# A change to a kernel

A Trainium2 kernel in raw Bass. Each change is traced through the code before it is run; then its result is given, and at the end why.

## The inputs

From the reference program:

~~~python
D_MODEL = 1024
BATCH = 1
SEQ = 256
DEPTH = 2
DEC_BATCH = 1
DEC_SEQ = 256
PAST_LEN = 128
N_EVEN = (DEPTH + 1) // 2
N_ODD = DEPTH // 2
EPS = 1e-6
SSD_HEADS = 16
SSD_HEAD_DIM = 64
SSD_INNER = SSD_HEADS * SSD_HEAD_DIM
SSD_GROUPS = 2
SSD_HPG = SSD_HEADS // SSD_GROUPS
SSD_STATE = 128
SSD_CONV = 3
SSD_CHUNK = 128
SSD_CONV_DIM = SSD_INNER + 2 * SSD_GROUPS * SSD_STATE
MLA_HEADS = 8
MLA_Q_LORA = 256
MLA_KV_LORA = 128
MLA_NOPE = 128
MLA_ROPE = 64
MLA_V = 128
MLA_QBLOCK = 128
ROPE_THETA = 10000.0
EVEN_IN = SSD_INNER + SSD_CONV_DIM + 2 * SSD_HEADS + MLA_Q_LORA + MLA_KV_LORA + MLA_ROPE
EVEN_MIX = SSD_INNER + MLA_HEADS * MLA_V
GLA_HEADS = 4
GLA_KEY = D_MODEL // 2
GLA_VAL = D_MODEL
GLA_HK = GLA_KEY // GLA_HEADS
GLA_HV = GLA_VAL // GLA_HEADS
GLA_GATE_RANK = 16
GLA_GATE_NORM = 16.0
GLA_CHUNK = 64
ODD_IN = 2 * GLA_KEY + 2 * GLA_VAL + 2 * GLA_GATE_RANK
D_FF = 2816
FFN_CONV = 3
kernel_name = 'hybrid_ssd_mla_gla_encoder'
~~~

The reference program's inputs, by name, type and shape:

~~~text
x_prompt: float32 [1, 256, 1024]
x_sample: float32 [1, 256, 1024]
hyb_w_in: float32 [1, 1024, 3040]
ssd_conv_w: float32 [1, 3, 1536]
ssd_conv_b: float32 [1, 1536]
ssd_a_log: float32 [1, 2, 16]
ssd_dt_bias: float32 [1, 2, 16]
ssd_d: float32 [1, 16]
ssd_norm_w: float32 [1, 1024]
mla_q_norm_w: float32 [1, 256]
mla_w_qb: float32 [1, 256, 1536]
mla_kv_norm_w: float32 [1, 128]
mla_w_kvb: float32 [1, 128, 2048]
hyb_w_out: float32 [1, 2048, 1024]
gla_w_in: float32 [1, 1024, 3104]
gla_w_gk2: float32 [1, 2, 16, 512]
gla_b_gk: float32 [1, 2, 512]
gla_norm_w: float32 [1, 256]
gla_w_out: float32 [1, 1024, 1024]
ffn_w_in: float32 [2, 1024, 5632]
ffn_conv_w: float32 [2, 3, 5632]
ffn_conv_b: float32 [2, 5632]
ffn_w_out: float32 [2, 2816, 1024]
norm_w: float32 [2, 4, 1024]
~~~

## The kernel

This version passes the check below. Parts that the changes do not touch are left out, as marked.

~~~python
# ... lines 1 to 3 stand in the diff
from concourse import mybir
F32, F32R = mybir.dt.float32, mybir.dt.float32r
ACT, ALU, AX = mybir.ActivationFunctionType, mybir.AluOpType, mybir.AxisListType
P = 128
D = 1024
KD = D // P
SEQ, NREQ = 256, 2
T = SEQ * NREQ
NBLK = T // P
# ... lines 13 to 15 left out
QLORA, NOPE, ROPE, MHEADS = 256, 128, 64, 8
QSCALE = float(NOPE + ROPE) ** -0.5
GLA_HEADS, CH = 4, 64
# ... lines 19 to 24 stand in the diff
          ("gin", 25, (KD,)), ("gout", 8, (KD,)), ("fin1", 2 * FF, (KD,)), ("fout1", 24, FOUT_PARTS)]
BASE, BLOCKS, _at = {}, [], 0
for _n, _c, _k in STREAM:
    BASE[_n] = _at
# ... lines 29 to 36 left out
    slot, after, loads, split_at = [], [], [], {}
# ... lines 38 to 52 left out
SLOT, AFTER, LOADS, SPLIT_AT = _slots()
# ... lines 54 to 57 left out
PAIRS = KD // 2
TURN = {0: 2, 1: 3, 2: 2, 3: 4}
GROUPED = {2: 4}
# ... lines 61 to 67 stand in the diff
CCOLS = {"ident": 0, "never": 128, "seldup": 384, "selrot": 512}
NCONST = 640
NEVER = -2.0 ** 30
def build_program(nc, x_in, w_stream, w_gk, params, consts, rope, glac, out):
    ctx = ExitStack()
    with ctx:
        sems = {}
        def sem(name):
            if name not in sems:
                sems[name] = ctx.enter_context(nc.semaphore(name))
            return sems[name]
        def sb(name, cols, dtype=F32, stack=ctx, parts=P):
            return stack.enter_context(nc.sbuf_tensor(name, [parts, cols], dtype))
        xres = sb("xres", KD * T)
        raw, wlo, whi = [], [], []
# ... lines 83 to 91 left out
        ubuf = [sb(f"ubuf{i}", T) for i in range(2)]
        with ExitStack() as s:
            xtok_late = sb("xtok1", NBLK * T, F32, s)
# ... lines 95 to 100 stand in the diff
        ones = sb("ones", SEQ)
        small = sb("small", 16)
        with ExitStack() as s:
            xw_hi = sb("xw_hi", KD * T, F32R, s)
            xw_lo = sb("xw_lo", KD * T, F32R, s)
# ... lines 106 to 109 left out
        with ExitStack() as s:
            sb("to_xw_chunk_4", 4 * T, F32, s)
            gsq = [sb(f"gsq{i}", T, F32, s) for i in range(4)]
            sb("to_att", 4 * T, F32, s)
            att = [sb(f"att{i}", NREQ * 2 * SEQ, F32, s) for i in range(2)]
        sb("xw_region", 2 * KD * T)
        with ExitStack() as s:
# ... lines 117 to 120 left out
            cosin = sb("cosin", 2 * T, F32, s)
            cst = sb("cst", NCONST - P, F32, s)
# ... lines 123 to 163 left out
            for i in range(SLOTS, MORE_SLOTS):
                slot(i, s)
# ... lines 166 to 171 stand in the diff
                with ExitStack() as q2:
                    wgk = sb("wgk", 2 * 4 * P, F32, q2)
                    lr = sb("lr", T, F32, q2)
                vtok = sb("vtok", NBLK * D, F32, q)
                lr_r = sb("lr_r", T, F32R, q)
                gl = sb("gl", 2 * GLA_HEADS * T, F32, q)
# ... lines 178 to 180 left out
                with ExitStack() as q2:
                    qx = [sb(f"qx{i}", NREQ * P, F32, q2) for i in range(2)]
                    sb("to_vtok", 4 * P, F32, q2)
                wgk_r = sb("wgk_r", 2 * 4 * P, F32R, q)
# ... lines 185 to 193 stand in the diff
        def ck(t, c, n=1):
            return t[:, bass.ds(c * T, n * T)]
        def ckr(t, c, r, n=1):
            return t[:].rearrange("p (c r s) -> p c r s", r=NREQ, s=SEQ)[:, c:c + n, r]
        def of_request(t, r, n=SEQ):
            return t[:, r * n:(r + 1) * n]
        def prm(name, c=0):
            return par[:, bass.ds(PCOLS[name] + c, 1)]
        def con(name, n=P):
            return cst[:, CCOLS[name] - P:CCOLS[name] - P + n]
        def req(ap):
            return ap.rearrange("p (r s) -> p r s", r=NREQ)
# ... lines 206 to 221 left out
        w_hi, w_lo, mm = sem("w_hi"), sem("w_lo"), sem("mm_block")
        def turns(eng, t0, t1, body):
            for t in range(t0, t1):
                body(t, t)
# ... lines 226 to 230 left out
                sp.wait_ge(sem("gla_s"), 2 * GLA_HEADS)
# ... lines 232 to 244 left out
        def his(act, at):
            for f in SPLIT_AT.get(at, ()):
                hi(act, f)
# ... lines 248 to 468 left out
        def dve_res(dve, k, m_tile):
# ... lines 470 to 490 left out
            def add(r, i):
# ... lines 492 to 512 left out
        def dve_res_low(dve, k, r, c):
            dve.wait_ge(sem("res_hi"), of("res_hi", k) + r * KD + c + 1)
            nc.vector.scalar_tensor_tensor(out=ckr(xw_lo, c, r)[:, 0], in0=ckr(xres, c, r)[:, 0],
# ... lines 516 to 522 stand in the diff
            nc.vector.tensor_tensor(wgk_r[low, :], wgk[low, :], wgk_r[low, :].bitcast(F32), ALU.subtract).then_inc(
                sem("gate_w"), 1)
        def dve_res_rstd(dve, k, sqx):
            for r in range(NREQ):
                dve.wait_ge(sem("res_sq"), of("res_sq", k) + (r + 1) * PAIRS)
                nc.vector.tensor_reduce(of_request(sqacc, r),
                                        sqx[:].rearrange("p (c r s) -> p r s c", c=KD, r=NREQ)[:, r], AX.X,
                                        ALU.add).then_inc(sem("res_red"), 1)
            dve.wait_ge(sem("res_sd"), of("res_sd", k) + 1)
            nc.vector.reciprocal(small[:, 12:16], small[:, 12:16]).then_inc(sem("res_rs"), 1)
# ... lines 533 to 535 left out
        def act_start(act):
            hi(act, 0)
            act.wait_ge(sem("par_in"), 16)
            for r in range(NREQ):
                for c in range(KD):
                    if c % 2 == 0:
                        act.wait_ge(sem(f"x_in{r * PAIRS + c // 2}"), 16)
                    nc.scalar.activation(ckr(xw_hi, c, r)[:, 0], ckr(xres, c, r)[:, 0], ACT.Copy,
                                         scale=prm("norm", x_norm(-1) + c)).then_inc(sem("res_hi"), 1)
# ... lines 545 to 640 left out
        def pe_hin(pe):
            base = BASE["hin"]
            pe_start(pe, [hbank(j) for j in range(3)])
            def block(j):
                if j == 22:
                    pe.wait_ge(sem("cb_set"), NBLK)
                elif j == 23:
                    pe.wait_ge(sem("hin_u"), 22)
                elif 5 <= j <= 20:
                    pe.wait_ge(sem("hin_u"), j - 2)
                product(pe, base + j, hbank(j)[:], xw_hi, xw_lo,
                        beside={1: lambda: pe_res_sums(pe, -1), 6: lambda: pe_res_spread(pe, -1)} if j == 3 else None)
# ... lines 653 to 659 stand in the diff
            for j in range(2 * SIDE, 24):
                block(j)
                if 0 <= j - TURN0 < NBLK:
# ... lines 663 to 669 left out
        def act_hin(act):
            base = BASE["hin"]
            def conv(t, ft):
                for u in range(2):
# ... lines 674 to 677 left out
                    nc.scalar.activation(cbuf[u][:], ubuf[u][:], ACT.Identity, bias=prm("cb", c),
                                         scale=prm("cw", 12 + c)).then_inc(sem("hin_mid"), 1)
# ... lines 680 to 726 left out
        def dve_hin(dve):
# ... lines 728 to 733 left out
            def first(u):
                dve.wait_ge(mm, base + 2 * CONV0 + u + 1)
                scaled(dve, ubuf[u][:], hbank(2 * CONV0 + u)).then_inc(sem("hin_u"), 1)
            dve_dt(dve, first)
            def conv(t, ft):
                for u in range(2):
                    c = 2 * t + u - 4
                    if c >= 2:
                        dve.wait_ge(mm, base + 2 * t + u + 1)
                        dve.wait_ge(sem("hin_taps"), 2 * c - 2)
                        scaled(dve, ubuf[u][:], hbank(2 * t + u)).then_inc(sem("hin_u"), 1)
                for u in range(2):
                    c = 2 * t + u - 4
                    dve_taps(dve, ubuf[u], cbuf[u], "cw", 12, c, "hin_mid", "hin_taps", c)
# ... lines 748 to 754 stand in the diff
                dve.wait_ge(mm, base + j + 1)
                if j < 2 * Z0 + 2:
# ... lines 757 to 759 left out
                scaled(dve, ubuf[u][:], hbank(j)).then_inc(sem("hin_u"), 1)
# ... lines 761 to 782 left out
        def act_dt(act):
            act.wait_ge(sem("hin_u"), 1)
            nc.scalar.activation(cbuf[2][0:64, :], mq[0:64, 0:T], ACT.Abs,
                                 bias=prm("dtb")[0:64]).then_inc(sem("dt_act"), 1)
# ... lines 787 to 855 left out
        def dve_dt_by_token(dve):
            dve.wait_ge(sem("dt_T"), 1)
# ... lines 858 to 864 stand in the diff
            nc.scalar.activation(never_r[:], con("never", 2 * P), ACT.Copy).then_inc(sem("picks"), 1)
# ... lines 866 to 1101 left out
        def act_mla_deviation(act):
            act.wait_ge(sem("dt_dve"), 12)
            for i, n in enumerate((P, QLORA)):
                act.wait_ge(sem("mla_ss"), i + 1)
                nc.scalar.activation(cbuf[2 + i][:], bank[6 + i][:], ACT.Sqrt, bias=prm("eps"),
                                     scale=1.0 / n).then_inc(sem("mla_sd"), 1)
# ... lines 1108 to 1121 left out
        def act_mla_prep(act):
            act.wait_ge(sem("mla_n"), 3)
            act.wait_ge(sem("ssd_y"), 8)
            for i in range(2):
                nc.scalar.activation(ck(qn_hi, i), ck(mq, 2 + i), ACT.Copy, scale=prm("qn", i)).then_inc(
                    sem("mla_hi"), 1)
            act.wait_ge(sem("ssd_y"), 12)
            nc.scalar.activation(ckv_hi[:], ck(mq, 1), ACT.Copy, scale=prm("kvn")).then_inc(sem("mla_hi"), 1)
        def dve_mla_low(dve):
            for i, (dst, src, w) in enumerate(((ck(qn_lo, 0), ck(qn_hi, 0), prm("qn", 0)),
# ... lines 1132 to 1134 left out
                nc.vector.scalar_tensor_tensor(out=dst, in0=ck(mq, 1 + (i + 1) % 3), scalar=w, in1=src.bitcast(F32),
                                               op0=ALU.mult, op1=ALU.subtract).then_inc(sem("mla_lo"), 1)
        def pe_mla_prep(pe):
            pe.wait_ge(sem("ssd_both"), HEADS - 1)
# ... lines 1139 to 1145 stand in the diff
                                        ALU.mult).then_inc(sem("mla_kd"), 1)
        def dve_mla_prep(dve):
            dve.wait_ge(sem("mla_kd"), 2)
            dve.wait_ge(sem("ssd_y"), 16)
            nc.vector.tensor_tensor(kre[:], kr_part[0][:], kr_part[1][:], ALU.add).then_inc(sem("mla_kd"), 1)
# ... lines 1151 to 1160 left out
        def pe_mla(pe):
# ... lines 1162 to 1164 left out
            def queries(i, u):
# ... lines 1166 to 1246 left out
            def values(n, frees=False):
                i, u = n // 2, n % 2
                pe.wait_ge(sem("mla_act"), made(i, 4))
                if n >= 2:
                    pe.wait_ge(sem("mla_olo"), n - 1)
                for r in range(NREQ):
                    pe.wait_ge(sem("mla_pT_dve" if r else "mla_pT_act"), n + 1)
                    for kb in range(2):
                        at = (2 * r + kb) * 2 * P + u * P
                        last = nc.tensor.matmul(bank[6 + u][:, r * SEQ:(r + 1) * SEQ], vp[i % 2][:, at:at + P],
                                                probT[:, r * T + kb * SEQ:r * T + (kb + 1) * SEQ],
                                                start=kb == 0, stop=kb == 1)
                        if frees and r == 0 and kb == 0:
                            last.then_inc(mm, 1)
                last.then_inc(sem("mla_o"), 1)
# ... lines 1262 to 1317 left out
            def outs(n):
                act.wait_ge(sem("mla_o"), n + 1)
                nc.scalar.activation(ck(co_hi, n), bank[6 + n % 2][:], ACT.Copy).then_inc(sem("mla_ohi"), 1)
# ... lines 1321 to 1355 left out
        def dve_mla(dve):
# ... lines 1357 to 1387 left out
            def outs(n):
                dve.wait_ge(sem("mla_ohi"), n + 1)
                nc.vector.tensor_tensor(ck(co_lo, n), bank[6 + n % 2][:], ck(co_hi, n).bitcast(F32),
                                        ALU.subtract).then_inc(sem("mla_olo"), 1)
# ... lines 1392 to 1415 left out
            turned(MHEADS - 1)
            outs(MHEADS - 1)
# ... lines 1418 to 1431 stand in the diff
            def gate(t):
                if t:
                    pe.wait_ge(sem("gate_min"), t)
                else:
                    pe.wait_ge(sem("gate_w"), 2)
# ... lines 1437 to 1467 stand in the diff
                if t:
                    his(act, base + 2 * t + 1)
                act.wait_ge(sem("gate_mm"), t + 1)
                if ft:
                    act.wait_ge(sem("gate_act"), 3 * t)
                nc.scalar.activation(cbuf[0][:], bank[4][:], ACT.Abs, bias=prm("bgk", t)).then_inc(sem("gate_act"), 1)
                act.wait_ge(sem("gate_act"), 3 * t + 1)
                nc.scalar.activation(cbuf[0][:], cbuf[0][:], ACT.Exp, scale=-1.0).then_inc(sem("gate_act"), 1)
                act.wait_ge(sem("gate_act"), 3 * t + 2)
                if ft:
# ... lines 1478 to 1499 stand in the diff
            return gl[:, t * T:(t + 1) * T].rearrange("p (c x) -> p c x", x=CH)
        def dve_from_middle(dve, t):
            d = t // GLA_HEADS
            at, last = slice(t * NREQ * NCH, (t + 1) * NREQ * NCH), 0 if d else CH - 1
            dve.wait_ge(sem("gate_scan"), t + 1)
            nc.vector.tensor_copy(ends[:, at].unsqueeze(2), chunks_of(t)[:, :, last:last + 1]).then_inc(
                sem("gate_ends"), 1)
            dve.wait_ge(sem("gate_ends"), t + 1)
            early = chunks_of(t)[:, d::2]
            nc.vector.tensor_tensor(early, early, ends[:, at][:, d::2].unsqueeze(2).broadcast_to([P, NREQ * NCH // 2, CH]),
                                    ALU.subtract).then_inc(sem("gate_mid"), 1)
        def dve_carries(dve):
            dve.wait_ge(sem("gate_ends"), G0)
            by_chunk = ends[:].rearrange("p (i c) -> p i c", c=NCH)
            nc.vector.tensor_tensor(carry[:].unsqueeze(2), by_chunk[:, :, 1:2], by_chunk[:, :, 2:3], ALU.add).then_inc(
# ... lines 1515 to 1533 stand in the diff
                        sem("gate_sub"), 1)
                    dve.wait_ge(sem("gate_sub"), t + 1)
                    nc.vector.tensor_tensor_scan(out=way(d, gl[:, bass.ds(t * T, T)]),
                                                 data0=way(d, gmask[:, d:d + T]), data1=way(d, ubuf[0][:]),
                                                 initial=0.0, op0=ALU.mult, op1=ALU.add).then_inc(
                                                     sem("gate_scan"), 1)
                return body
            dve.wait_ge(mm, base + 1)
            scaled(dve, lr[:], gbank(0)).then_inc(sem("gin_u"), 1)
            dve.wait_ge(sem("gin_u"), 1)
            nc.vector.tensor_copy(lr_r[:], lr[:]).then_inc(sem("gate_lr"), 1)
            dve.wait_ge(sem("gate_lr"), 1)
# ... lines 1546 to 1593 stand in the diff
            if n == 0:
# ... lines 1595 to 1607 stand in the diff
            return bank[5 if hd == 3 else 4]
        def sbank(d, r):
            return bank[2 * (1 - d) + r]
        def pe_gla(pe):
            def scores(n):
                hd, d = n // 2, n % 2
                pe.wait_ge(sem("gla_kk"), n + 1)
                pe.wait_ge(sem("gla_q"), 2 * n + 2)
                if hd:
                    pe.wait_ge(sem("gla_att_b" if d else "gla_att_f"), 2 * hd)
                elif d == 0:
# ... lines 1619 to 1639 stand in the diff
                    for r in range(NREQ):
                        for s in range(2):
                            at = (2 * r + s) * D + hd * 2 * P + w * P
                            last = nc.tensor.matmul(bank[5 + w][:, r * SEQ:(r + 1) * SEQ], vtok[:, at:at + P],
                                                    att[hd % 2][:, (2 * r + s) * SEQ:(2 * r + s + 1) * SEQ],
                                                    start=s == 0, stop=s == 1)
                    last.then_inc(sem("gla_o"), 1)
# ... lines 1647 to 1654 left out
                last.then_inc(sem("gla_ss"), 1)
# ... lines 1656 to 1660 left out
            def outs(hd):
                base = BASE["gout"]
                for c in range(GROUPED[2]):
                    if hd == 0:
                        pe.wait_ge(w_lo, base + c + 1)
                    for k in (2 * hd, 2 * hd + 1):
                        if c == 0:
                            pe.wait_ge(sem("gla_lo"), k + 1)
                        first, last = three(base + c, bank[c][:], ck(xw_hi, k), ck(xw_lo, k), k, k == 0, k == KD - 1)
                    if hd == GLA_HEADS - 1:
                        last.then_inc(mm, 1)
# ... lines 1672 to 1694 left out
        def act_gla(act):
            def cross_scores(hd, d):
                act.wait_ge(sem("gla_db" if d else "gla_df"), 2 * hd + 2)
                if hd >= 2:
                    act.wait_ge(sem("gla_o"), 2 * hd - 2)
                for r in range(NREQ):
# ... lines 1701 to 1716 stand in the diff
                nc.scalar.activation(gsum[:, at], bank[7][:, at], ACT.Sqrt, bias=prm("eps"),
                                     scale=1.0 / (2 * P)).then_inc(sem("gla_sd"), 1)
            def high(hd):
# ... lines 1720 to 1736 stand in the diff
            cross_scores(3, 0)
            outs(2)
            deviation(1)
            cross_scores(3, 1)
            act.wait_ge(sem("gla_s"), 8)
# ... lines 1742 to 1751 left out
        def dve_gla(dve):
            dve.wait_ge(mm, BASE["gin"] + 25)
            def gated(hd):
                dve.wait_ge(sem("gla_spread"), hd + 1)
                for w in range(2):
# ... lines 1757 to 1759 left out
                    nc.vector.scalar_tensor_tensor(out=ubuf[w][:], in0=ck(gqkv, 8 + c), scalar=prm("glan", w),
                                                   in1=rstd_bank(hd)[:], op0=ALU.mult, op1=ALU.mult).then_inc(
                                                       sem("gla_fin"), 1)
                    dve.wait_ge(sem("gla_fin"), 2 * c + 1)
                    nc.vector.tensor_tensor(ck(gg, c), ck(gg, c), ubuf[w][:], ALU.mult).then_inc(sem("gla_fin"), 1)
            def blocks(ap):
                return ap.rearrange("p (b x) -> p b x", x=P)[:, 0::3]
            def own_scores(hd, d):
# ... lines 1768 to 1784 stand in the diff
                nc.vector.reciprocal(gsum[:, at], gsum[:, at]).then_inc(sem("gla_rs"), 1)
            def low(hd):
                if hd == 1:
                    dve.wait_ge(sem("gla_lo"), 2)
                dve.wait_ge(sem("gla_o"), 2 * hd + 2)
                for c in (2 * hd, 2 * hd + 1):
                    dve.wait_ge(sem("gla_hi"), c + 1)
                    nc.vector.tensor_tensor(ck(xw_lo, c), ck(gg, c), ck(xw_hi, c).bitcast(F32),
# ... lines 1793 to 1806 stand in the diff
            own_scores(3, 1)
# ... lines 1808 to 1817 left out
        def pool_gla(pool):
            def squares(hd):
# ... lines 1820 to 1827 stand in the diff
            squares(1)
            squares(2)
            pool.wait_ge(sem("gla_s"), 8)
# ... lines 1831 to 1838 left out
        block = ctx.enter_context(nc.Block())
        @block.sync
        def _(sp):
# ... lines 1842 to 1849 left out
            sp.dma_start(ident[:], consts[:, 0:P]).then_inc(sem("ident_in"), 16)
            for f in range(3, TOTAL):
# ... lines 1852 to 1857 left out
                load(sp, f)
            for r in range(NREQ):
                for i in range(PAIRS):
                    if r == NREQ - 1 and i == PAIRS - 1:
# ... lines 1862 to 1875 stand in the diff
            act_out(act, 0, m_hyb)
# ... lines 1877 to 1884 left out
            act_fin(act, 1)
# ... lines 1886 to 1893 stand in the diff
            pool_hin(pool)
# ... lines 1895 to 1904 left out
            m, x = (ckr(t, KD - 2, 1, 2) for t in (m_ffn, xres))
# ... lines 1906 to 1913 stand in the diff
            nc.vector.memset(ones[:], 1.0).then_inc(sem("ones_set"), 1)
# ... lines 1915 to 1949 left out
def _tiles(w, cols):
    kt = w.shape[0] // P
    return w[:, cols].reshape(kt, P, -1, P).transpose(2, 1, 0, 3)
def _by_chunk(v):
    return v.reshape(-1, P).T
def _layout(i):
    a = np.arange
    f32 = np.float32
    sample = {}
# ... lines 1959 to 1966 left out
    queries, keys = [], []
    for h in range(0, MHEADS, 2):
        q_at, kv_at = h * (NOPE + ROPE), h * 2 * P
        nope = [q_at + a(P), q_at + NOPE + ROPE + a(P)]
        rope = np.concatenate([q_at + NOPE + a(ROPE), q_at + 2 * NOPE + ROPE + a(ROPE)])
        queries.append(np.concatenate([_tiles(qb, c)[0] for c in (*nope, rope)], 1))
        keys.append(np.concatenate([kvb[:, kv_at + o:kv_at + o + P].reshape(P, 1, P) for o in (0, 2 * P, P, 3 * P)], 1))
    sample["mla"] = np.concatenate([np.stack(queries), np.stack(keys)], 2)
    sample["hout"] = _tiles(i["hyb_w_out"][0], a(D)).reshape(KD, P, 2, KD, P).transpose(0, 2, 1, 3, 4)
    for l in range(2):
        inner = np.stack([a(FF * P).reshape(FF, P), FF * P + a(FF * P).reshape(FF, P)], 1).reshape(-1)
        sample[f"fin{l}"] = _tiles(i["ffn_w_in"][l], inner)
# ... lines 1979 to 1985 stand in the diff
    wgk = np.zeros((P, 2, 4 * P), f32)
    for d in range(2):
        for part in range(3):
            wgk[32 * part + 16 * d:32 * part + 16 * d + 16, d] = i["gla_w_gk2"][0, d]
    sample["wgk"] = wgk.reshape(P, -1)
    par = np.zeros((P, NPARAM), f32)
    def put(name, v, rows=slice(None)):
        par[rows, PCOLS[name]:PCOLS[name] + v.shape[1]] = v
# ... lines 1994 to 2004 left out
    put("bgk", _by_chunk(i["gla_b_gk"][0]))
    put("glan", _by_chunk(i["gla_norm_w"][0]))
    for l in range(2):
# ... lines 2008 to 2013 stand in the diff
    f32 = np.float32
    n = np.arange(P)
    eye = np.eye(P, dtype=f32)
    up = (n[None, :] >= n[:, None]).astype(f32)
    never = f32(NEVER) * np.concatenate([1 - up.T, 1 - up], 1)
    half = n % ROPE
# ... lines 2020 to 2024 left out
    cst = np.concatenate([eye, never, dup, selrot], 1)
    inv = (f32(1.0) / (f32(10000.0) ** (np.arange(0, ROPE, 2, dtype=f32) / f32(ROPE)))).astype(f32)
    ang = np.arange(SEQ, dtype=f32)[:, None] * inv[None, :]
# ... lines 2028 to 2035 stand in the diff
    nc = bacc.Bacc("TRN2", target_bir_lowering=False, num_devices=1)
    data = _layout({k: np.asarray(v) for k, v in inputs.items()})
    cst, rope, glac = _constants()
# ... lines 2039 to 2049 left out
~~~

## The check

Each version is built for the chip and then run in the instruction-level simulator with its race detector on. The run must end, and the outputs must be finite and agree with the reference within bounds. A version can fail by a data race, a semaphore race, a deadlock, NaN or inf, wrong values, a read of memory that it has not written, or a refusal by the build. The simulator fills memory that was never written with NaN and refuses most reads of bytes that still belong to an earlier tile.

## Change 1, to the kernel above

~~~diff
--- before.py
+++ after.py
@@ -1,3 +1,4 @@
+import math
 from contextlib import ExitStack
 import concourse.bass as bass
 import numpy as np
@@ -19,6 +20,7 @@
 NCH = SEQ // CH
 GK_NORM = 1.0 / 16.0
 QG = float(P) ** -0.5
+AHEAD = 6
 FF = 2816 // P
 FOUT_PARTS = (8, 7, 7)
 STREAM = [("hin", 24, (KD,)), ("mla", 8, (6, 4)), ("hout", 16, (KD,)), ("fin0", 2 * FF, (KD,)), ("fout0", 24, FOUT_PARTS),
@@ -61,7 +63,7 @@
 PCOLS = {}
 _at = 0
 for _n, _c in [("norm", 64), ("cw", 36), ("cb", 12), ("dtb", 1), ("alog", 1), ("dskip", 8), ("ssdn", 8), ("qn", 2),
-               ("kvn", 1), ("bgk", 8), ("glan", 2), ("fw0", 132), ("fw1", 132), ("fb0", 44), ("fb1", 44), ("eps", 1)]:
+               ("kvn", 1), ("bgk", 8), ("glan", 2), ("fw0", 132), ("fw1", 132), ("fb0", 44), ("fb1", 44), ("eps", 1), ("lnqg", 1)]:
     PCOLS[_n] = _at
     _at += _c
 NPARAM = _at
@@ -95,6 +97,9 @@
         with ExitStack() as s:
             vp1 = sb("vp1", NBLK * 2 * P, F32, s)
             prob1 = sb("prob1", 4 * SEQ, F32, s)
+        with ExitStack() as s:
+            sb("to_cbuf2", 2 * T, F32, s)
+            qx4, qx5 = (sb(f"qx{i}", NREQ * P, F32, s) for i in (4, 5))
         cbuf = [sb(f"cbuf{i}", T) for i in range(4)]
         par = sb("par", NPARAM)
         ident = sb("ident", P)
@@ -166,6 +171,9 @@
         with ExitStack() as s:
             sqx_ffn = sb("sqx_ffn", KD * T, F32, s)
         with ExitStack() as s:
+            with ExitStack() as q:
+                sb("to_gqkv_chunk_12", 12 * T, F32, q)
+                qt4, ek4, qt5, ek5 = (sb(name, T, F32, q) for name in ("qt4", "ek4", "qt5", "ek5"))
             gqkv = sb("gqkv", 16 * T, F32, s)
             gg = sb("gg", 8 * T, F32, s)
             with ExitStack() as q:
@@ -185,9 +193,10 @@
                 with ExitStack() as q2:
                     qx += [sb(f"qx{i}", NREQ * P, F32, q2) for i in (2, 3)]
                 gmask = sb("gmask", T + CH, F32, q)
-                tri = sb("tri", 3 * P, F32, q)
-                ek = [sb(f"ek{i}", T, F32, q) for i in range(4)]
-                qt = [sb(f"qt{i}", T, F32, q) for i in range(4)]
+                tri = sb("tri", 2 * P, F32, q)
+                ek = [sb(f"ek{i}", T, F32, q) for i in range(4)] + [ek4, ek5]
+                qt = [sb(f"qt{i}", T, F32, q) for i in range(4)] + [qt4, qt5]
+                qx += [qx4, qx5]
             with ExitStack() as q:
                 m_gla = sb("m_gla", KD * T, F32, q)
         bank = [ctx.enter_context(nc.psum_tensor(f"bank{i}", [P, T], F32)) for i in range(8)]
@@ -516,7 +525,7 @@
                                            scalar=prm("norm", x_norm(k) + c), in1=ckr(xw_hi, c, r)[:, 0].bitcast(F32),
                                            op0=ALU.mult, op1=ALU.subtract).then_inc(sem("res_lo"), 1)
         def dve_gate_weights(dve):
-            dve.wait_ge(sem("wgk_in"), 16)
+            dve.wait_ge(sem("gla_in"), 48)
             nc.vector.tensor_copy(wgk_r[:], wgk[:]).then_inc(sem("gate_w"), 1)
             dve.wait_ge(sem("gate_w"), 1)
             low = slice(64, 96)
@@ -653,7 +662,7 @@
             for j in range(3, 2 * SIDE):
                 if j == 4:
                     pe.wait_ge(sem("ident_in"), 16)
-                    pe.wait_ge(sem("cst_in"), 16)
+                    pe.wait_ge(sem("cst_in"), 32)
                 block(j)
             pe_dt_turn(pe)
             pe_mla_squares(pe)
@@ -748,7 +757,7 @@
             turns(dve, CONV0, SIDE, conv)
             dve_dt_by_token(dve)
             turns(dve, SIDE, Z0, conv)
-            dve.wait_ge(sem("cst_in"), 16)
+            dve.wait_ge(sem("cst_in"), 32)
             dve.wait_ge(sem("ident_in"), 16)
             for j in range(2 * Z0, 24):
                 u = j % 2
@@ -858,7 +867,7 @@
             nc.vector.tensor_copy(cols[:], bank[2][:]).then_inc(sem("dt_dve"), 1)
         def act_picks(act):
             act.wait_ge(sem("ident_in"), 16)
-            act.wait_ge(sem("cst_in"), 16)
+            act.wait_ge(sem("cst_in"), 32)
             for h in (slice(0, 64), slice(64, 128)):
                 nc.scalar.activation(ident_r[h, :], ident[h, h], ACT.Copy).then_inc(sem("picks"), 1)
             nc.scalar.activation(eye_r[:], ident[:], ACT.Copy).then_inc(sem("picks"), 1)
@@ -1139,7 +1148,6 @@
             nc.tensor.matmul(bank[2][:], con("seldup"), ck(mq, 0), start=True, stop=True)
             nc.tensor.matmul(bank[3][:], con("selrot"), ck(mq, 0), start=True, stop=True).then_inc(sem("mla_kr"), 1)
         def dve_mla_rotated(dve):
-            dve.wait_ge(sem("rope_in"), 16)
             dve.wait_ge(sem("mla_kr"), 1)
             for i in range(2):
                 nc.vector.tensor_tensor(kr_part[i][:], bank[2 + i][:], cosin[:, i * T:(i + 1) * T],
@@ -1418,14 +1426,22 @@
         def pool_mla(pool):
             for i in range(8):
                 los(pool, BASE["mla"] + i)
-        G0 = 8
+        G0, V0 = 8, 9
+        def gin_evicted(j):
+            return j + 1 if j < V0 else j + 1 - KD
+        def value_bank(g, b):
+            return bank[(0, 1, 2, 3)[b] if g else (2, 3, 5, 6)[b]]
         def gbank(j):
             return bank[(2, 3, 5)[j] if j < 3 else (0, 1, 5, 6)[(j - 3) % 4]]
         def pe_gin(pe):
             base = BASE["gin"]
             pe_group(pe, 1, "gin", [gbank(j) for j in range(3)])
             def block(j):
-                if j >= 5:
+                if j >= V0 + KD + 4:
+                    pe.wait_ge(sem("gin_u"), gin_evicted(j - 4))
+                elif j >= V0 + KD:
+                    pe.wait_ge(sem("vtok_dve" if (j - V0) % 2 else "vtok_act"), (j - V0 - KD) // 2 + 2)
+                elif j >= 5:
                     pe.wait_ge(sem("gin_u"), {5: 3, 6: 1}.get(j, j - 3))
                 product(pe, base + j, gbank(j)[:], xw_hi, xw_lo,
                         beside={6: lambda: pe_res_sums(pe, 1), 8: lambda: pe_res_spread(pe, 1)} if j == 3 else None)
@@ -1437,31 +1453,41 @@
                     pe.wait_ge(sem("gate_lr"), 2)
                 nc.tensor.matmul(bank[4][:], wgk_r[:, t * P:(t + 1) * P], lr_r[:], start=True, stop=True).then_inc(
                     sem("gate_mm"), 1)
-            for j in range(3, 1 + 2 * G0):
-                block(j)
+            def values(g, i):
+                f = base + V0 + 4 * g + i
+                s = SLOT[f]
+                pe.wait_ge(w_lo, f + 1)
+                for b in range(NBLK):
+                    if i == 0 and g == 0 and b >= 2:
+                        pe.wait_ge(sem("gin_u"), 4 + b)
+                    elif i == 0 and g and b < 2:
+                        pe.wait_ge(sem("gin_u"), 8 + b)
+                    elif i == 0 and g:
+                        pe.wait_ge(sem("vtok_dve" if b % 2 else "vtok_act"), 1)
+                    for k in range(2):
+                        xh, xl = (ck(t, 2 * i + k)[:, b * P:(b + 1) * P] for t in (xw_hi, xw_lo))
+                        wh, wl = (ck(t, k) for t in (whi[s], wlo[s]))
+                        o = value_bank(g, b)[:]
+                        nc.tensor.matmul(o, xh, wh, start=i == 0 and k == 0, stop=False)
+                        nc.tensor.matmul(o, xh, wl, start=False, stop=False)
+                        last = nc.tensor.matmul(o, xl, wh, start=False, stop=i == 3 and k == 1)
+                last.then_inc(mm, 1)
+            for j in range(3, V0 + KD):
+                if j < V0:
+                    block(j)
+                else:
+                    values((j - V0) // 4, (j - V0) % 4)
                 if 4 <= j <= 6:
                     gate(j - 4)
                 elif j >= 7 and j % 2:
                     gate((j - 1) // 2)
-            for t in range(G0, 12):
-                block(1 + 2 * t)
-                blk = t - G0
-                if blk:
-                    pe.wait_ge(sem("vtok_act"), blk)
-                    pe.wait_ge(sem("vtok_dve"), blk)
-                else:
-                    pe.wait_ge(sem("gin_u"), 17)
-                for half in range(2):
-                    for c in range(4):
-                        last = nc.tensor.transpose(bank[2 + half][:, c * P:(c + 1) * P],
-                                                   ck(gqkv, 8 + half * 4 + c)[:, blk * P:(blk + 1) * P], ident[:])
-                    last.then_inc(sem("v_T"), 1)
-                block(2 + 2 * t)
+            for j in range(V0 + KD, 25):
+                block(j)
         def act_gla_loads(act):
             act.wait_ge(sem("out_m"), of("out_m", 2))
-            act.dma_start(wgk[:], w_gk).then_inc(sem("wgk_in"), 16)
-            act.dma_start(gmask[:], glac[:, 0:T + CH]).then_inc(sem("gmask_in"), 16)
-            act.dma_start(tri[:], glac[:, T + CH:T + CH + 3 * P]).then_inc(sem("tri_in"), 16)
+            act.dma_start(wgk[:], w_gk).then_inc(sem("gla_in"), 16)
+            act.dma_start(gmask[:], glac[:, 0:T + CH]).then_inc(sem("gla_in"), 16)
+            act.dma_start(tri[:], glac[:, T + CH:T + CH + 2 * P]).then_inc(sem("gla_in"), 16)
         def act_gin(act):
             base = BASE["gin"]
             def body(t, ft):
@@ -1478,22 +1504,30 @@
                     act.wait_ge(sem("gate_sub"), t)
                 nc.scalar.activation(cbuf[1][:], cbuf[0][:], ACT.Ln, bias=ones[:, 0:1]).then_inc(sem("gate_act"), 1)
                 his(act, base + 2 * t + 2)
-            turns(act, 0, G0, body)
+            def values(g):
+                act.wait_ge(mm, base + V0 + 4 * g + 4)
+                for b in (0, 2):
+                    nc.scalar.activation(vtok[:, b * D + g * T:b * D + (g + 1) * T], value_bank(g, b)[:], ACT.Copy,
+                                         scale=small[:, 12 + b:13 + b]).then_inc(sem("vtok_act"), 1)
+            turns(act, 0, 6, body)
+            values(0)
+            turns(act, 6, G0, body)
+            values(1)
             act.wait_ge(sem("carry_set"), 1)
             nc.scalar.activation(carry[:], carry[:], ACT.Exp, scale=GK_NORM).then_inc(sem("carry_exp"), 1)
             act.wait_ge(sem("gate_mid"), G0)
             for n in range(4):
                 act_gate_exps(act, n)
+            his(act, base + 1 + 2 * G0)
+            for n in range(4, AHEAD):
+                act_gate_exps(act, n)
             for t in range(G0, 12):
                 for u in range(2):
                     j = 1 + 2 * t + u
-                    his(act, base + j)
-                    act.wait_ge(sem("gin_u"), j + 1)
+                    if j > 1 + 2 * G0:
+                        his(act, base + j)
+                    act.wait_ge(sem("gin_u"), gin_evicted(j))
                     nc.scalar.activation(ck(gg, j - 17), ubuf[u][:], ACT.Silu).then_inc(sem("gin_silu"), 1)
-                    if u == 0:
-                        act.wait_ge(sem("v_T"), 2 * (t - G0) + 1)
-                        nc.scalar.activation(vtok[:, (t - G0) * D:(t - G0) * D + T], bank[2][:], ACT.Copy).then_inc(
-                            sem("vtok_act"), 1)
         def way(d, ap):
             return ap[:, ::-1] if d else ap
         def chunks_of(t):
@@ -1515,19 +1549,28 @@
                 sem("carry_set"), 1)
         def dve_gin(dve):
             base = BASE["gin"]
+            def values(g):
+                dve.wait_ge(mm, base + V0 + 4 * g + 4)
+                for b in (1, 3):
+                    nc.vector.tensor_scalar(vtok[:, b * D + g * T:b * D + (g + 1) * T], value_bank(g, b)[:],
+                                            small[:, 12 + b:13 + b], None, ALU.mult).then_inc(sem("vtok_dve"), 1)
             def part(d):
+                def least(t, ft):
+                    if ft:
+                        dve.wait_ge(sem("gate_scan"), t)
+                    dve.wait_ge(sem("gate_act"), 3 * t + 1)
+                    nc.vector.tensor_scalar(ubuf[0][:], bank[4][:], prm("bgk", t), 0.0, ALU.add,
+                                            ALU.min).then_inc(sem("gate_min"), 1)
                 def body(t, ft):
-                    for u in range(2):
+                    for u in range(2 if t < GLA_HEADS else 0):
                         dve.wait_ge(mm, base + 2 * t + u + 2)
                         scaled(dve, ck(gqkv, 2 * t + u), gbank(1 + 2 * t + u)).then_inc(sem("gin_u"), 1)
-                        if u == 0 and t:
-                            dve_from_middle(dve, t - 1)
                         if u == (t < 3):
-                            if ft:
-                                dve.wait_ge(sem("gate_scan"), t)
-                            dve.wait_ge(sem("gate_act"), 3 * t + 1)
-                            nc.vector.tensor_scalar(ubuf[0][:], bank[4][:], prm("bgk", t), 0.0, ALU.add,
-                                                    ALU.min).then_inc(sem("gate_min"), 1)
+                            least(t, ft)
+                    if t >= GLA_HEADS:
+                        least(t, ft)
+                    if ft:
+                        dve_from_middle(dve, t - 1)
                     dve.wait_ge(sem("gate_act"), 3 * t + 3)
                     dve.wait_ge(sem("gate_min"), t + 1)
                     nc.vector.tensor_tensor(ubuf[0][:], ubuf[0][:], cbuf[1][:], ALU.subtract).then_inc(
@@ -1546,48 +1589,38 @@
             low = slice(32, 64)
             nc.vector.tensor_tensor(lr_r[low, :], lr[low, :], lr_r[low, :].bitcast(F32), ALU.subtract).then_inc(
                 sem("gate_lr"), 1)
-            dve.wait_ge(sem("gmask_in"), 16)
-            dve.wait_ge(sem("tri_in"), 16)
             part(0)(0, 0)
             turns(dve, 1, 4, part(0))
-            turns(dve, 4, G0 - 1, part(1))
-            part(1)(G0 - 1, G0 - 1)
+            turns(dve, 4, 6, part(1))
+            values(0)
+            turns(dve, 6, G0, part(1))
             dve_from_middle(dve, G0 - 1)
             dve_carries(dve)
+            values(1)
             for t in range(G0, 12):
                 for u in range(2):
                     dve.wait_ge(mm, base + 2 * t + u + 2)
                     if t > G0:
                         dve.wait_ge(sem("gin_silu"), 2 * (t - G0) + u - 1)
                     scaled(dve, ubuf[u][:], gbank(1 + 2 * t + u)).then_inc(sem("gin_u"), 1)
-                    if u == 0:
-                        dve.wait_ge(sem("v_T"), 2 * (t - G0) + 2)
-                        nc.vector.tensor_copy(vtok[:, (t - G0) * D + T:(t - G0 + 1) * D], bank[3][:]).then_inc(
-                            sem("vtok_dve"), 1)
-                        if t == 11:
-                            dve_keys(dve, 2)
-                if t == G0 + 1:
-                    for n in range(2):
+                if t > G0:
+                    for n in (2 * (t - G0) - 2, 2 * (t - G0) - 1):
                         dve_keys(dve, n)
         def pool_gin(pool):
             for at in range(BASE["gin"] + 1, BASE["gin"] + 25):
                 los(pool, at)
-                if at == BASE["gin"] + 21:
-                    pool_queries(pool, 0)
-                    pool_queries(pool, 1)
-                if at == BASE["gin"] + 23:
-                    pool_queries(pool, 2)
-                    pool_queries(pool, 3)
+                if at >= BASE["gin"] + 19:
+                    pool_queries(pool, at - BASE["gin"] - 19)
         def act_gate_exps(act, n):
             hd, d = n // 2, n % 2
-            if n >= 4:
-                act.wait_ge(sem("gla_s"), n - 3)
+            if n >= AHEAD:
+                act.wait_ge(sem("gla_s"), n - AHEAD + 1)
             f = slice((d * GLA_HEADS + hd) * T, (d * GLA_HEADS + hd + 1) * T)
-            nc.scalar.activation(qt[n % 4][:], gl[:, f], ACT.Exp, scale=GK_NORM).then_inc(sem("gla_e"), 1)
-            nc.scalar.activation(ek[n % 4][:], gl[:, f], ACT.Exp, scale=-GK_NORM).then_inc(sem("gla_e"), 1)
+            nc.scalar.activation(qt[n % AHEAD][:], gl[:, f], ACT.Exp, bias=prm("lnqg"), scale=GK_NORM).then_inc(sem("gla_e"), 1)
+            nc.scalar.activation(ek[n % AHEAD][:], gl[:, f], ACT.Exp, scale=-GK_NORM).then_inc(sem("gla_e"), 1)
         def dve_keys(dve, n):
             dve.wait_ge(sem("gla_e"), 2 * n + 2)
-            nc.vector.tensor_tensor(ek[n % 4][:], ck(gqkv, 4 + n // 2), ek[n % 4][:], ALU.mult).then_inc(
+            nc.vector.tensor_tensor(ek[n % AHEAD][:], ck(gqkv, 4 + n // 2), ek[n % AHEAD][:], ALU.mult).then_inc(
                 sem("gla_kk"), 1)
         def pool_queries(pool, n):
             hd, d = n // 2, n % 2
@@ -1595,13 +1628,13 @@
                 pool.wait_ge(sem("carry_exp"), 1)
                 pool.wait_ge(sem("gate_mm"), G0)
             pool.wait_ge(sem("gla_e"), 2 * n + 1)
-            nc.gpsimd.tensor_tensor(qt[n % 4][:], ck(gqkv, hd), qt[n % 4][:], ALU.mult).then_inc(sem("gla_q"), 1)
+            nc.gpsimd.tensor_tensor(qt[n % AHEAD][:], ck(gqkv, hd), qt[n % AHEAD][:], ALU.mult).then_inc(sem("gla_q"), 1)
             pool.wait_ge(sem("gla_q"), 2 * n + 1)
-            if n >= 4:
-                pool.wait_ge(sem("gla_s"), n - 3)
+            if n >= AHEAD:
+                pool.wait_ge(sem("gla_s"), n - AHEAD + 1)
             at = (d * GLA_HEADS + hd) * NREQ
-            nc.gpsimd.tensor_tensor(req(qx[n % 4][:]),
-                                    req(qt[n % 4][:])[:, :, P * (1 - d):P * (2 - d)],
+            nc.gpsimd.tensor_tensor(req(qx[n % AHEAD][:]),
+                                    req(qt[n % AHEAD][:])[:, :, P * (1 - d):P * (2 - d)],
                                     carry[:, at:at + NREQ].unsqueeze(2).broadcast_to([P, NREQ, P]),
                                     ALU.mult).then_inc(sem("gla_q"), 1)
         def rstd_bank(hd):
@@ -1619,21 +1652,21 @@
                     pe.wait_ge(sem("vtok_act"), 4)
                     pe.wait_ge(sem("vtok_dve"), 4)
                 else:
-                    pe.wait_ge(sem("gin_u"), 25)
+                    pe.wait_ge(sem("gin_u"), gin_evicted(24))
                 for r in range(NREQ):
                     out = sbank(d, r)
                     def against(s, queries, to):
                         return nc.tensor.matmul(out[:, s * SEQ + to * P:s * SEQ + (to + 1) * P],
-                                                ek[n % 4][:, r * SEQ + s * P:r * SEQ + (s + 1) * P], queries,
+                                                ek[n % AHEAD][:, r * SEQ + s * P:r * SEQ + (s + 1) * P], queries,
                                                 start=True, stop=True)
                     for s in range(2):
-                        against(s, qt[n % 4][:, r * SEQ + s * P:r * SEQ + (s + 1) * P], s)
-                    last = against(d, of_request(qx[n % 4], r, P), 1 - d)
+                        against(s, qt[n % AHEAD][:, r * SEQ + s * P:r * SEQ + (s + 1) * P], s)
+                    last = against(d, of_request(qx[n % AHEAD], r, P), 1 - d)
                 last.then_inc(sem("gla_s"), 1)
             def values(hd):
                 pe.wait_ge(sem("gla_att_f"), 2 * hd + 2)
                 pe.wait_ge(sem("gla_att_b"), 2 * hd + 2)
-                pe.wait_ge(sem("gla_dg"), hd + 1)
+                pe.wait_ge(sem("gla_db"), 2 * hd + 2)
                 for w in range(2):
                     if hd:
                         pe.wait_ge(sem("gla_osq"), 2 * hd - 1 + w)
@@ -1701,16 +1734,16 @@
                     at = (2 * r + d) * SEQ + (1 - d) * P
                     nc.scalar.activation(att[hd % 2][:, at:at + P],
                                          sbank(d, r)[:, d * SEQ + (1 - d) * P:d * SEQ + (2 - d) * P],
-                                         ACT.Copy, scale=QG).then_inc(sem("gla_att_b" if d else "gla_att_f"), 1)
+                                         ACT.Copy).then_inc(sem("gla_att_b" if d else "gla_att_f"), 1)
+            def out(hd, w):
+                act.wait_ge(sem("gla_o"), 2 * hd + w + 1)
+                nc.scalar.activation(ck(gqkv, 8 + 2 * hd + w), bank[5 + w][:], ACT.Copy).then_inc(sem("gla_om"), 1)
+                if hd >= 2:
+                    act.wait_ge(sem("gla_ss"), hd - 1)
+                nc.scalar.activation(gsq[2 * (hd % 2) + w][:], bank[5 + w][:], ACT.Square).then_inc(sem("gla_osq"), 1)
             def outs(hd):
                 for w in range(2):
-                    act.wait_ge(sem("gla_o"), 2 * hd + w + 1)
-                    nc.scalar.activation(ck(gqkv, 8 + 2 * hd + w), bank[5 + w][:], ACT.Copy).then_inc(
-                        sem("gla_om"), 1)
-                    if hd >= 2:
-                        act.wait_ge(sem("gla_ss"), hd - 1)
-                    nc.scalar.activation(gsq[2 * (hd % 2) + w][:], bank[5 + w][:], ACT.Square).then_inc(
-                        sem("gla_osq"), 1)
+                    out(hd, w)
             def deviation(hd):
                 act.wait_ge(sem("gla_ss"), hd + 1)
                 at = slice(hd * NBLK, (hd + 1) * NBLK)
@@ -1720,17 +1753,16 @@
                 for c in (2 * hd, 2 * hd + 1):
                     act.wait_ge(sem("gla_fin"), 2 * c + 2)
                     nc.scalar.activation(ck(xw_hi, c), ck(gg, c), ACT.Copy).then_inc(sem("gla_hi"), 1)
+            cross_scores(0, 0)
+            cross_scores(0, 1)
+            cross_scores(1, 0)
             nc.scalar.activation(small[:, 5:6], prm("eps"), ACT.Exp)
-            cross_scores(0, 0)
-            act_gate_exps(act, 4)
-            cross_scores(0, 1)
-            act_gate_exps(act, 5)
-            cross_scores(1, 0)
             act_gate_exps(act, 6)
-            outs(0)
+            out(0, 0)
             cross_scores(1, 1)
+            out(0, 1)
+            cross_scores(2, 0)
             act_gate_exps(act, 7)
-            cross_scores(2, 0)
             outs(1)
             deviation(0)
             cross_scores(2, 1)
@@ -1768,17 +1800,16 @@
                 if hd >= 2 and d == 0:
                     dve.wait_ge(sem("gla_o"), 2 * hd - 2)
                 dve.wait_ge(sem("gla_s"), 2 * hd + d + 1)
-                mask = tri[:, d * P:(d + 1) * P].bitcast(mybir.dt.uint32).unsqueeze(1).broadcast_to([P, 2, P])
+                own = [blocks(of_request(att[hd % 2], r, T)) for r in range(NREQ)]
                 if d:
                     dve.wait_ge(sem("gla_df"), 2 * hd + 2)
-                for r in range(NREQ):
-                    nc.vector.copy_predicated(blocks(of_request(att[hd % 2], r, T)), mask, blocks(sbank(d, r)[:])).then_inc(
-                        sem("gla_db" if d else "gla_df"), 1)
-                if d:
-                    dve.wait_ge(sem("gla_db"), 2 * hd + 2)
-                    own = att[hd % 2][:].rearrange("p (r b x) -> p r b x", r=NREQ, x=P)[:, :, 0::3]
-                    twice = tri[:, 2 * P:3 * P].unsqueeze(1).unsqueeze(1).broadcast_to([P, NREQ, 2, P])
-                    nc.vector.tensor_tensor(own, own, twice, ALU.mult).then_inc(sem("gla_dg"), 1)
+                    mask = tri[:, P:2 * P].bitcast(mybir.dt.uint32).unsqueeze(1).broadcast_to([P, 2, P])
+                    for r in range(NREQ):
+                        nc.vector.copy_predicated(own[r], mask, blocks(sbank(d, r)[:])).then_inc(sem("gla_db"), 1)
+                else:
+                    mask = tri[:, 0:P].unsqueeze(1).broadcast_to([P, 2, P])
+                    for r in range(NREQ):
+                        nc.vector.tensor_tensor(own[r], blocks(sbank(d, r)[:]), mask, ALU.mult).then_inc(sem("gla_df"), 1)
             def reciprocals(hd):
                 at = slice(hd * NBLK, (hd + 1) * NBLK)
                 dve.wait_ge(sem("gla_sd"), hd + 1)
@@ -1793,14 +1824,11 @@
                                             ALU.subtract).then_inc(sem("gla_lo"), 1)
             own_scores(0, 0)
             own_scores(0, 1)
-            dve_keys(dve, 3)
             own_scores(1, 0)
-            dve_keys(dve, 4)
-            dve_keys(dve, 5)
+            dve_keys(dve, 6)
             own_scores(1, 1)
+            dve_keys(dve, 7)
             own_scores(2, 0)
-            dve_keys(dve, 6)
-            dve_keys(dve, 7)
             own_scores(2, 1)
             reciprocals(0)
             own_scores(3, 0)
@@ -1820,8 +1848,6 @@
                 pool.wait_ge(sem("gla_osq"), 2 * hd + 2)
                 s0, s1 = gsq[2 * (hd % 2)], gsq[2 * (hd % 2) + 1]
                 nc.gpsimd.tensor_tensor(s0[:], s0[:], s1[:], ALU.add).then_inc(sem("gla_sq"), 1)
-            for n in (4, 5):
-                pool_queries(pool, n)
             squares(0)
             for n in (6, 7):
                 pool_queries(pool, n)
@@ -1862,14 +1888,13 @@
                         break
                     sp.wait_ge(sem("res_x"), of("res_x", 3) + r * PAIRS + i + 1)
                     sp.dma_start(ckr(out, 2 * i, r, 2), ckr(xres, 2 * i, r, 2)).then_inc(sem("out_stored"), 16)
-            sp.wait_ge(sem("out_stored"), (NREQ * PAIRS - 1) * 16)
-            sp.wait_ge(sem("last_stored"), 16)
+            sp.wait_ge(sem("out_stored"), NREQ * PAIRS * 16)
         @block.scalar
         def _(act):
             act.dma_start(par[:], params).then_inc(sem("par_in"), 16)
             act_start(act)
             act.dma_start(cst[:], consts[:, P:NCONST]).then_inc(sem("cst_in"), 16)
-            act.dma_start(cosin[:], rope).then_inc(sem("rope_in"), 16)
+            act.dma_start(cosin[:], rope).then_inc(sem("cst_in"), 16)
             act_hin(act)
             act_ssd(act)
             act_mla(act)
@@ -1886,8 +1911,8 @@
             act_out(act, 3, m_ffn)
             act.wait_ge(sem("last_sp"), 1)
             nc.scalar.activation(rstd[:, 0:SEQ], bank[5][:, 0:SEQ], ACT.Copy).then_inc(sem("last_rstd"), 1)
-            act.wait_ge(sem("last_x"), 1)
-            act.dma_start(ckr(out, KD - 2, 1, 2), ckr(xres, KD - 2, 1, 2)).then_inc(sem("last_stored"), 16)
+            act.wait_ge(sem("last_x"), 2)
+            act.dma_start(ckr(out, KD - 2, 1, 2), ckr(xres, KD - 2, 1, 2)).then_inc(sem("out_stored"), 16)
         @block.gpsimd
         def _(pool):
             pool_start(pool)
@@ -1906,8 +1931,8 @@
             pool.wait_ge(sem("out_m"), of("out_m", 4))
             pool.wait_ge(sem("last_rstd"), 1)
             nc.gpsimd.tensor_tensor(m, m, rstd[:, 0:SEQ].unsqueeze(1).broadcast_to([P, 2, SEQ]), ALU.mult).then_inc(
-                sem("last_t"), 1)
-            pool.wait_ge(sem("last_t"), 1)
+                sem("last_x"), 1)
+            pool.wait_ge(sem("last_x"), 1)
             nc.gpsimd.tensor_tensor(x, x, m, ALU.add).then_inc(sem("last_x"), 1)
         @block.vector
         def _(dve):
@@ -1979,7 +2004,9 @@
         sample[f"fout{l}"] = _tiles(i["ffn_w_out"][l], a(D))
     lr0 = 3072
     lr = np.tile(lr0 + a(32), 4)
-    sample["gin"] = _tiles(i["gla_w_in"][0], np.concatenate([lr, a(2048), 2048 + a(1024)]))
+    others = _tiles(i["gla_w_in"][0], np.concatenate([lr, a(D), 2 * D + a(D)])).reshape(-1, P, D)
+    values = i["gla_w_in"][0][:, D:2 * D].reshape(KD // 2, 2, P, 2, T).transpose(3, 0, 2, 1, 4).reshape(-1, P, D)
+    sample["gin"] = np.concatenate([others[:9], values, others[9:]])
     sample["gout"] = _tiles(i["gla_w_out"][0], a(D))
     for n, c, k in STREAM:
         sample[n] = np.ascontiguousarray(sample[n]).reshape(c // len(k), P, sum(k) * P)
@@ -2008,6 +2035,7 @@
         put(f"fw{l}", _by_chunk(i["ffn_conv_w"][l]))
         put(f"fb{l}", _by_chunk(i["ffn_conv_b"][l]))
     put("eps", np.full((P, 1), EPS, f32))
+    put("lnqg", np.full((P, 1), math.log(QG), f32))
     sample["par"] = par
     return sample
 def _constants():
@@ -2028,8 +2056,7 @@
     cos, sin = (np.tile(t(ang).T.astype(f32), (2, NREQ)) for t in (np.cos, np.sin))
     table = [np.concatenate(rows) for rows in ((cos, sin), (sin, cos))]
     gmask = np.tile((np.arange(T + CH) % CH != 0).astype(f32), (P, 1))
-    later = up.T < 1
-    return cst, np.concatenate(table, 1), np.concatenate([gmask, later.astype(f32), up.T, f32(QG) * (1 + eye)], 1)
+    return cst, np.concatenate(table, 1), np.concatenate([gmask, up + eye, 1 - up], 1)
 def kernel(**inputs):
     import concourse.bacc as bacc
     from concourse.bass_utils import run_bass_kernel_spmd
~~~

### Trace

1. Hunks in order.
 - Header: `math`, `AHEAD = 6`, column `lnqg`.
 - SBUF: `qx4`, `qx5` overlaid on `cbuf[2]`; `qt4, ek4, qt5, ek5` on `gqkv` chunks 12 to 15; `tri` cut to 2P.
 - Semaphores: `wgk_in`, `gmask_in`, `tri_in` merged into `gla_in`; `rope_in` into `cst_in`; `last_t` into `last_x`; `last_stored` into `out_stored`.
 - `pe_gin`: values computed token-major in banks 2,3,5,6, then 0,1,2,3. The transposes and `v_T` go.
 - `act_gin`, `dve_gin`, `pool_gin`: new evictions, exps, keys and queries for n = 0..5.
 - GLA phase: modulus AHEAD, QG moved into the exp bias, forward mask by multiply, `gla_dg` removed, ACT and DVE orders changed.
 - Host: weight layout, `lnqg`, `glac` tables.

2. Merged semaphores. `gla_in` gets three DMAs of 16, and `wait_ge(sem("gla_in"), 48)` passes only with all landed. DVE runs it before using `wgk`, and `gmask` and `tri` are read later on the same engine. `cst_in` totals 32 and every printed wait asks 32. DVE waits it in `dve_hin`, before `cosin` is used in `dve_mla_rotated`. `out_stored` gets 7 SP stores plus one from ACT, which is 8*16, and `NREQ * PAIRS * 16` is 128. `last_x` goes 1 then 2, and ACT waits 2. All full counts.

3. Does `pe_gin` overwrite an unevicted bank? Blocks 0..8 use banks 2,3,5,0,1,5,6,0,1.
 - `values(0,0)`: banks 2 and 3 held j=0,1, covered by block(8) waiting `gin_u` 5. Bank 5 held j=5 and waits 6; bank 6 held j=6 and waits 7.
 - `values(1,0)`: bank 0 held j=7 and waits 8; bank 1 held j=8 and waits 9. Bank 2 waits `vtok_act` 1, bank 3 waits `vtok_dve` 1; those are the first evictions of group 0.
 - j=17 (bank 5) waits `vtok_act` 2, j=18 (bank 6) `vtok_dve` 2, j=19 (bank 0) `vtok_act` 3, j=20 (bank 1) `vtok_dve` 3.
 - j=21 waits `gin_evicted(17)` = 10, the eviction after nine. j=24 waits `gin_evicted(20)` = 13.
 The banks are closed by these counts. Each bank has one start at i=0, k=0, and no other group opens in it before its stop.

4. Values arithmetic. `ck(t, k)` of a 1024-column weight block is 512 columns for row chunk 2i+k. The host transpose (g, i, p, k, column) agrees. Eviction scales token block b by `small[:, 12 + b:13 + b]`, which `dve_res_rstd` made before `scaled` raised `gin_u`. PE waited on `gin_u` before raising `mm`, so ACT sees it too.

5. Progress through gin. ACT `values(0)` follows t=5, which calls `his(act, base + 12)`, and needs PE through f=12. Gates 4 and 5 come at j=9 and 11, and gate 6 only at j=13. DVE `values(0)` follows its body(5), which needs `gate_act` 18, given by ACT body(5). `values(1)` follows t=7 on both engines, and gate(7) at j=15 needs least(6) only. The call `his(act, base + 1 + 2 * G0)` stands after the exps of 0..3, and those need `gate_mid` 8, which DVE gives before its own `values(1)`. No cycle in the printed lines; the inside of `_slots` is left out.

6. Overlays. `qt4, ek4` lie in chunks 12 and 13, `qt5, ek5` in 14 and 15. Evictions of q and k now fill only chunks 0..7. Output of head 2 writes chunks 12, 13 after `gla_o` 5; `values(2)` needs scores 4 and 5 first. `qx4` and `qx5` fill the 512 columns of `cbuf[2]`, while gates use `cbuf[0]` and `cbuf[1]`. Slots 0 and 1 are reused at n=6,7 after `gla_s` 1 and 2.

7. Masks. `up[p, x]` is x>=p. Forward writes score*(up+eye), diagonal doubled; backward replaces where `1 - up` is nonzero, x<p. That equals the old result with QG now in the query exponent. One PSUM tensor input per DVE multiply is legal. PE waits `gla_db` in place of `gla_dg`, and `gla_db` is raised by the last DVE write of the own blocks.

8. Order of the GLA phase, ACT against DVE. ACT now runs:
 `cross_scores(0,0)`, `(0,1)`, `(1,0)`, `act_gate_exps(act, 6)`, `out(0, 0)`, `cross_scores(1, 1)`, `out(0, 1)`, `cross_scores(2, 0)`, `act_gate_exps(act, 7)`.
 DVE runs: `own_scores(0,0)`, `(0,1)`, `(1,0)`, `dve_keys(dve, 6)`, `own_scores(1, 1)`, `dve_keys(dve, 7)`, `own_scores(2, 0)`.
 n=6: keys wait `gla_e` 14. ACT reaches exps(6) after cross(1,0), which waits `gla_df` 4, given by `own_scores(1,0)` before keys(6). That pair moves.

9. n=7: does it move too? DVE, after own(1,1), meets `dve.wait_ge(sem("gla_e"), 2 * n + 2)`, 16. Only `act_gate_exps` raises `gla_e`, twice per n: six calls in gin give 12, n=6 gives 14, so 16 requires exps(7). On ACT exps(7) stands behind `cross_scores(2, 0)`, which begins `act.wait_ge(sem("gla_db" if d else "gla_df"), 2 * hd + 2)`, that is `gla_df` >= 6. Only own scores with d=0 raise `gla_df`, twice each: own(0,0) and own(1,0) give 4. The 5 and 6 come from `own_scores(2, 0)`, which DVE issues after `dve_keys(dve, 7)`.

10. Can either side slip past? The two queues are each in order, and both waits stand in program order before the instruction that frees the other. The version before had exps(7) before cross(2,0), and keys(6) and keys(7) after own(2,0). The change swapped both. ACT waits for DVE and DVE for ACT, on every schedule. PE and Pool contribute nothing to `gla_e` or `gla_df`.

11. Weighing: semaphore merges, banks, layout, overlays and masks close on printed lines. The cycle between `gla_e` 16 and `gla_df` 6 is certain and lies after the gin phase, where no earlier fault was found. The forecast is a deadlock in the GLA phase.

Verdict before the run: it deadlocks (chance of passing: 2 in 100).

### Result

The version deadlocked.

~~~text
DeadlockException: Deadlock detected!
simulate(): machine quiescent with 31 timeline(s) still parked — deadlock:
  Core 0: DVE waits for ACT, ACT waits for DVE.
  Core 0: DVE is stuck at I-4388 (TensorTensor, kernel.py:1623): gla_e (Sem190) is 14 and must be >= 16. ACT I-1891 (Activation, kernel.py:1619) would add 1, but comes 3 instructions after I-1887, where ACT is stuck; 1 more instruction would add to it.
  Core 0: ACT is stuck at I-1887 (EventSemaphore, just before kernel.py:1735): gla_df (Sem193) is 4 and must be >= 6. DVE I-4391 (TensorTensor, kernel.py:1812) would add 1, but comes 2 i
~~~

## Trying a fix

Step 9 found it: DVE's I-4388 is `dve_keys(dve, 7)`, holding `gla_e` 14 of 16; ACT's I-1887 opens `cross_scores(2, 0)`, holding `gla_df` 4 of 6. Moving the keys behind `own_scores(2, 0)`, their place before the change, leaves ACT's new order whole.

~~~diff
--- before.py
+++ after.py
@@ -1828,6 +1828,6 @@
             dve_keys(dve, 6)
             own_scores(1, 1)
+            own_scores(2, 0)
             dve_keys(dve, 7)
-            own_scores(2, 0)
             own_scores(2, 1)
             reciprocals(0)
~~~

`own_scores(2, 0)` needs `gla_s` 5 and `gla_o` 2, which rest on n up to 4 and head 0, so it raises `gla_df` to 6 without keys 7. ACT then reaches exps 7 and `gla_e` 16. No count or space changes. The left-out PE order accepted keys 7 here before. A race or wrong value later in the GLA phase may have been hidden, but the overlays and masks recount cleanly. Chance of passing: 88 in 100.

The patched version passed the check.

The pass confirms that moving keys 7 breaks the cycle, and that no second fault stood behind it in the simulator; the patched version was not run on a chip. It cures the fault with no added wait, and gives up only the early issue of keys 7 ahead of `own_scores(2, 0)`. Putting `act_gate_exps(act, 7)` ahead of `cross_scores(2, 0)` would break the same cycle, untried. No hunk was tested alone.

## Why change 1 failed

The rule comes from the code: on two engines that each run in program order, a wait that stands ahead of the increment the other engine needs, on both sides, can never be met. Before the change `act_gate_exps(act, 7)` came ahead of `cross_scores(2, 0)`, and both key calls after `own_scores(2, 0)`, so neither half of the cycle existed.

A chip would hang too (not run): the Trainium skill's page on debugging hangs names unsatisfiable semaphore waits as a cause.

The trace in hindsight. The forecast was right. Steps 9 and 10 decided it and hold: the counts of step 9 are those of the message, and step 10 closed the cycle from program order on both engines.

Step 5 left the inside of `_slots` unseen, and step 6 could not see every user of `cbuf[2]`. The patched version differs from the failing one only in the order of two DVE calls and passed, so the simulator found no fault in the semaphore merges, value banks, overlays and masks of steps 2 to 7. That pass alone does not prove them on a chip. The trace named no second fault.

To carry over. When calls are reordered on one or both of two engines that exchange semaphores, write both sequences side by side and, for each wait, count the increments issued ahead of the point where the other engine blocks. Check moved pairs one by one: here n = 6 was sound and n = 7 was not.
